# A change to a kernel

A Trainium2 kernel in Tile. Each change is traced through the code before it is run; then its result is given, and at the end why.

## The inputs

From the reference program:

~~~python
D_MODEL = 1024
BATCH = 1
SEQ = 1024
DEPTH = 1
GRID_W = 64
CTX_LEN = 256
S5_WIDTH = 512
S5_GROUP_CH = 16
S5_GROUPS = S5_WIDTH // S5_GROUP_CH
S5_STATE = 64
DT_MIN = 1e-3
DT_MAX = 1e-1
CONV_WIDTH = 512
CONV_K = 3
N_EXPERT_GROUPS = 4
EXPERTS_PER_GROUP = 8
N_EXPERTS = N_EXPERT_GROUPS * EXPERTS_PER_GROUP
EXPERT_FF = 512
TOP_K_IN_GROUP = 2
EXPERT_BLOCK = 128
IN_PROJ_WIDTH = S5_WIDTH + 3 * CONV_WIDTH + 2 * D_MODEL
ALPHA = (2.0 * DEPTH) ** 0.25
BETA = (8.0 * DEPTH) ** -0.25
LN_EPS = 1e-6
POS_BASE = 10000.0
kernel_name = 'hybrid_s5_shortconv_hmoe_prefix_block'
~~~

The reference program's inputs, by name, type and shape:

~~~text
x: float32 [1, 1024, 1024]
c: float32 [1, 1024]
ctx: float32 [1, 256, 1024]
c_ctx: float32 [1024]
w_ada: float32 [1, 1024, 6144]
b_ada: float32 [1, 6144]
w_in: float32 [1, 1024, 4096]
s5_log_dt_f: float32 [1, 32]
s5_a_re_f: float32 [1, 32, 64]
s5_a_im_f: float32 [1, 32, 64]
s5_b_re_f: float32 [1, 32, 64, 16]
s5_b_im_f: float32 [1, 32, 64, 16]
s5_c_re_f: float32 [1, 32, 16, 64]
s5_c_im_f: float32 [1, 32, 16, 64]
s5_log_dt_b: float32 [1, 32]
s5_a_re_b: float32 [1, 32, 64]
s5_a_im_b: float32 [1, 32, 64]
s5_b_re_b: float32 [1, 32, 64, 16]
s5_b_im_b: float32 [1, 32, 64, 16]
s5_c_re_b: float32 [1, 32, 16, 64]
s5_c_im_b: float32 [1, 32, 16, 64]
s5_d: float32 [1, 32, 16]
s5_w_glu_val: float32 [1, 512, 1024]
s5_w_glu_gate: float32 [1, 512, 1024]
conv_w: float32 [1, 3, 512]
conv_w_out: float32 [1, 512, 1024]
w_o: float32 [1, 1024, 1024]
ln1_g: float32 [1, 1024]
ln1_b: float32 [1, 1024]
router_w_group: float32 [1, 1024, 4]
router_b_group: float32 [1, 4]
router_w_expert: float32 [1, 1024, 32]
router_b_expert: float32 [1, 32]
exp_w_gate: float32 [1, 32, 1024, 512]
exp_w_up: float32 [1, 32, 1024, 512]
exp_w_down: float32 [1, 32, 512, 1024]
ln2_g: float32 [1, 1024]
ln2_b: float32 [1, 1024]
~~~

## The kernel

This version passes the check below. Parts that the changes do not touch are left out, as marked.

~~~python
import math
from itertools import count
from contextlib import ExitStack
import concourse.bass as bass
import concourse.tile as tile
from concourse import mybir
from concourse.masks import make_identity
from concourse._compat import with_exitstack
F32 = mybir.dt.float32
F32R = mybir.dt.float32r
BF16 = mybir.dt.bfloat16
I32 = mybir.dt.int32
AF = mybir.ActivationFunctionType
ALU = mybir.AluOpType
AX = mybir.AxisListType
PSUM = bass.MemoryType.PSUM
DRAM = bass.MemoryType.DRAM
P = 128
T = 1024
D = 1024
NT = T // P
NK = D // P
NE = 32
FF = 512
NPAIR = 16
CH = 8
NJ = T // CH
NJC = 32
ALPHA = 2.0 ** 0.25
EPS = 1e-6
SLOTS = 128
NB = 8
BIG = 128.0
HUGE = 1e30
MAGIC = 12582912.0
# ... lines 36 to 43 left out
def block_kernel(ctx: ExitStack, tc: tile.TileContext, I, out):
    nc = tc.nc
    V, S, G, PE = nc.vector, nc.scalar, nc.gpsimd, nc.tensor
    def pool(stack, name, bufs=1, **kw):
        return stack.enter_context(tc.tile_pool(name=name, bufs=bufs, reuse_waits="tile", **kw))
# ... lines 49 to 51 left out
    def dram(name, shape, dtype=F32):
        return scratch.tile(shape, dtype, tag=name, name=name)
    def sb(pl, name, shape, dtype=F32, **kw):
        return pl.tile(shape, dtype, tag=kw.pop("tag", name), name=name, **kw)
# ... lines 56 to 76 left out
    def split(hi, lo, src, eng=None):
        S.activation(hi, src, AF.Copy)
        (eng or V).tensor_tensor(lo, src, hi.bitcast(F32), op=ALU.subtract)
    def mm3(ps, a, b, first, last):
        PE.matmul(ps, a[0], b[0], start=first, stop=False)
        PE.matmul(ps, a[0], b[1], start=False, stop=False)
        PE.matmul(ps, a[1], b[0], start=False, stop=last)
    def ln_stats(pl, src):
        st = sb(pl, "st", [P, 2, 6])
        V.bn_stats(st[:, 0, :], src[:, 0:512])
        V.bn_stats(st[:, 1, :], src[:, 512:1024])
        mv = sb(pl, "mv", [P, 2])
        V.bn_aggr(mv, st)
        ve = sb(pl, "ve", [P, 1])
        V.tensor_scalar(ve, mv[:, 1:2], EPS, None, op0=ALU.add)
        rs = sb(pl, "rs", [P, 1])
        G.tensor_tensor(rs, ve, neghalf, op=ALU.pow)
        return mv[:, 0:1], rs
    mid = ExitStack()
    uj = sb(pool(mid, "uj"), "uj", [P, 32, CH, 16])
# ... lines 97 to 115 left out
    def prep_small(sp):
        sh = [P, 2, NPAIR]
        def t(name):
            return sb(sp, name, sh, bufs=1)
        sa = sb(sp, "sa", [P, 6, NPAIR], bufs=1)
        S.dma_start(sa, I["s5_a"])
# ... lines 122 to 126 left out
        def exp_to(o, x):
            V.tensor_scalar(x, x, 88.0, -87.0, op0=ALU.min, op1=ALU.max)
            yield
            V.tensor_scalar(kk, x, LOG2E, MAGIC, op0=ALU.mult, op1=ALU.add)
# ... lines 131 to 154 left out
        V.tensor_scalar(kk, th, INV2PI, MAGIC, op0=ALU.mult, op1=ALU.add)
        yield
        V.tensor_scalar(kk, kk, MAGIC, None, op0=ALU.subtract)
# ... lines 158 to 161 left out
        V.tensor_scalar(th, th, 0.5, None, op0=ALU.mult)
# ... lines 163 to 169 left out
        for n in range(5, 0, -1):
            sg = -1.0 if n % 2 else 1.0
            V.scalar_tensor_tensor(sn, sn, sg / math.factorial(2 * n + 1), t2, op0=ALU.add, op1=ALU.mult)
            yield
            V.scalar_tensor_tensor(cs, cs, sg / math.factorial(2 * n), t2, op0=ALU.add, op1=ALU.mult)
            yield
        V.scalar_tensor_tensor(t1, sn, 1.0, th, op0=ALU.add, op1=ALU.mult)
        yield
        V.tensor_scalar(cs, cs, 1.0, None, op0=ALU.add)
        yield
        V.scalar_tensor_tensor(sn, t1, 2.0, cs, op0=ALU.mult, op1=ALU.mult)
# ... lines 181 to 237 left out
        def bro(ap):
            return ap.unsqueeze(3).to_broadcast([P, 2, NPAIR, 16])
        bre, bim = sbm[:, 0:2], sbm[:, 2:4]
        for r, (x, y), op in ((0, (bre, bim), ALU.subtract), (1, (bim, bre), ALU.add)):
# ... lines 242 to 252 left out
    RW = {}
    def fetch(key, src, shape):
        RW[key] = sb(rawp, "raw", shape)
        ld(RW[key], src)
    PIECES = [x + 8 * y for x in range(8) for y in range(2)]
    XT = {}
    def load_x(key, src):
        XT[key] = sb(lp, "xt", [P, D], bufs=3)
        ld(XT[key], src)
# ... lines 262 to 267 left out
    def on_pe(n, w):
        for k in range(NK):
            PE.matmul(mt_ps[:, n, :], w[:, k, :], sc[:, k, :], start=(k == 0), stop=(k == NK - 1))
    def on_dve(n, w):
        acc = sb(lp, "acc", [P, 2, P])
        for k in range(NK):
            for v in range(2):
                if k == 0:
                    V.tensor_scalar(acc[:, v], w[:, 0, :], sc[:, 0, v:v + 1], None, op0=ALU.mult)
                else:
                    V.scalar_tensor_tensor(acc[:, v], w[:, k, :], sc[:, k, v:v + 1], acc[:, v], op0=ALU.mult, op1=ALU.add)
                yield
        for v in range(2):
            PE.matmul(mt_ps[:, n, v:v + 1], acc[:, v], ones, start=True, stop=True)
    small = prep_small(lp)
    for x, n in enumerate(PIECES):
        w = RW.pop(n)
        if x % 2 == 0:
            on_pe(n, w)
        else:
            for _ in on_dve(n, w):
                next(small, None)
        if x + 4 < len(PIECES):
            n = PIECES[x + 4]
            fetch(n, I["w_ada"][n], [P, NK, P])
        else:
            i = x + 4 - len(PIECES)
            fetch(("u", i), I["w_u"][i], [P, 2, 512])
# ... lines 296 to 298 left out
    for _ in small:
        pass
    bTb = bT.unsqueeze(2).to_broadcast([P, 16, 2])
    V.scalar_tensor_tensor(modT[:, 0:8], mt_ps[:, 0:8], 0.0, bTb[:, 0:8], op0=ALU.add, op1=ALU.add)
    V.scalar_tensor_tensor(modT[:, 8:16], mt_ps[:, 8:16], 1.0, bTb[:, 8:16], op0=ALU.add, op1=ALU.add)
    CO = T - 2 * P
    XN = {}
    def ln_a(key):
        xt = XT.pop(key)
        if type(key) is int:
            pp = sb(ps1, "pp", [P, 512])
            PE.matmul(pp, sel[:, key, :], cemb, start=True, stop=True)
            G.tensor_tensor(xt[:, 0:512], xt[:, 0:512], posr, op=ALU.add)
            V.tensor_add(xt[:, 512:1024], xt[:, 512:1024], pp)
            ld(xs_d[key], xt)
        mu, rs = ln_stats(lp, xt)
        XN[key] = sb(lp, "xn", [P, D])
        V.tensor_scalar(XN[key], xt, mu, rs, op0=ALU.subtract, op1=ALU.mult)
    def ln_b(key):
        xn = XN.pop(key)
        which, off = (0, key * P) if type(key) is int else (1, CO + key[1] * P)
        for q in range(2):
            pt = sb(ps1, "tp", [P, 4, P], bufs=3)
# ... lines 322 to 330 left out
            V.tensor_copy(a, tm)
            (G if q else V).tensor_tensor(b, tm, a.bitcast(F32), op=ALU.subtract)
    wuh = sb(wup, "wuh", [P, NK, 512], F32R)
    wul = sb(wup, "wul", [P, NK, 512], F32R)
    def split_u(i):
        split(wuh[:, 2 * i:2 * i + 2], wul[:, 2 * i:2 * i + 2], RW.pop(("u", i)), G)
    def gemm_x(i):
        pu = sb(ps1, "pu", [P, 512], bufs=2)
        for k in range(NK):
            mm3(pu, (hh[:, k, i * P:(i + 1) * P], hl[:, k, i * P:(i + 1) * P]), (wuh[:, k, :], wul[:, k, :]), k == 0, k == NK - 1)
        S.activation(uj[:, :, i, :], pu.rearrange("p (g c) -> p g c", c=16), AF.Copy)
    UT, UC = {}, {}
    def ctx_gemm(m):
        pu = sb(ps1, "pu", [P, 512], bufs=2)
        for k in range(NK):
            mm3(pu[:, 0:256], (wuh[:, k, m * P:(m + 1) * P], wul[:, k, m * P:(m + 1) * P]),
                (hh[:, k, CO:T], hl[:, k, CO:T]), k == 0, k == NK - 1)
        UT[m] = sb(lp, "ut", [P, 256])
        S.activation(UT[m], pu[:, 0:256], AF.Copy)
    def ctx_t1(m):
        UC[m] = sb(wup, "ucj", [NJC, 8, CH, 16], bufs=2)
        for q in range(2):
            pt = sb(ps1, "tp", [P, 4, P], bufs=3)
            for z in range(4):
                s_ = 4 * q + z
                PE.transpose(pt[0:NJC, z, :], UT[m][:, s_ * NJC:(s_ + 1) * NJC], ident)
            V.tensor_copy(UC[m][:, :, 4 * q:4 * q + 4, :].rearrange("p g s c -> p s g c"),
                          pt[0:NJC].rearrange("p s (g c) -> p s g c", c=16))
    def ctx_t2(m):
        pt = sb(ps1, "tp", [P, 512], bufs=3)
        for z in range(8):
            PE.transpose(pt[:, z * NJC:(z + 1) * NJC], UC[m][:, z].rearrange("p s c -> p (s c)"), ident[0:NJC, 0:NJC])
        split(uch[:, 8 * m:8 * m + 8], ucl[:, 8 * m:8 * m + 8], pt[:, 0:256].rearrange("p (a b) -> p a b", a=8))
    seq_x = [0, 1, ("c", 0), ("c", 1), 2, 3, 4, 5, 6, 7]
    src_x = [I["x"][k] if type(k) is int else I["ctx"][k[1]] for k in seq_x]
    load_x(seq_x[2], src_x[2])
    for i in range(4):
# ... lines 368 to 394 left out
    def ada_rest(q, pl, ps, tag, **kw):
# ... lines 396 to 401 left out
        pb = sb(ps, tag, [P, 512], **kw)
        PE.matmul(pb[0:1, 0:P], ones, acc, start=True, stop=True)
        br, mr = sb(pl, "br", [1, P]), sb(pl, "mr", [1, P])
        ld(br, I["b_ada"][0:1, 2048 + q * P:2048 + (q + 1) * P])
        V.tensor_add(mr, pb[0:1, 0:P], br)
        ld(mod_d[q // 8:q // 8 + 1, (q % 8) * P:(q % 8 + 1) * P], mr)
    def gemm_unit(u):
        w = sb(rawq, "raw", [P, NK, P])
        ld(w, I["w_r"][u])
        wh, wl = sb(wq, "wh", [P, NK, P], F32R), sb(wq, "wl", [P, NK, P], F32R)
        split(wh, wl, w, G)
        pg = [sb(ps2, f"g{n}", [P, 512], bufs=2) for n in range(2)]
        for n in range(2):
            for k in range(NK):
                mm3(pg[n], (wh[:, k, :], wl[:, k, :]), (hh[:, k, n * 512:(n + 1) * 512], hl[:, k, n * 512:(n + 1) * 512]),
                    k == 0, k == NK - 1)
        return pg
    def merge_unit(u):
        pg = gemm_unit(12 + u)
        for n in range(2):
            sg = sb(sgp, "sg", [P, 512])
            S.activation(sg, pg[n], AF.Sigmoid)
            S.dma_start(sig_d[u, :, n * 512:(n + 1) * 512], sg)
# ... lines 425 to 434 left out
    QN = 4
    full = [P, QN, CH, 16]
    def cmul(eng, n, q, tab, d, lo, a, b, c_, d_, op_re, op_im):
        sl = slice(QN * q, QN * q + QN)
        def pw(r):
            return tab[:, d, r, sl, lo:lo + CH].unsqueeze(3).to_broadcast(full)
        def mt(ap):
            return ap[:, sl].unsqueeze(2).to_broadcast(full)
        re, im, x, y = (sb(sp, f"c{n}{z}", full) for z in "rixy")
        eng.tensor_tensor(re, pw(0), mt(a), op=ALU.mult)
# ... lines 445 to 448 left out
        eng.tensor_tensor(im, im, y, op=op_im)
        return re, im
    def store(dst, hi, lo):
        for n, s_ in enumerate((hi, lo)):
            ld(dst(n), s_.bitcast(F32))
    def prep_v(q, d):
        tab, lo = (pd, 1) if d == 0 else (pa, 0)
        br, bi = bb[:, 0, d], bb[:, 1, d]
        vv = cmul(V, 0, q, tab, d, lo, br, bi, bi, br, ALU.subtract, ALU.add)
        for r in range(2):
            pt = sb(ps2, "t", [P, 4, P], bufs=4)
            for z in range(4):
                PE.transpose(pt[:, z, :], vv[r][:, z].rearrange("p a b -> p (a b)"), ident)
            svh, svl = sb(sp, "svh", [P, 8, 64], F32R, bufs=2), sb(sp, "svl", [P, 8, 64], F32R, bufs=2)
            split(svh, svl, pt.rearrange("p z (g n) -> p (z g) n", g=2))
            dr = (2 * d + r) * 64
            store(lambda n: w_d[n, 8 * q:8 * q + 8, :, dr:dr + 64].rearrange("g s n -> s g n"), svh, svl)
    def prep_r(q):
# ... lines 467 to 476 left out
        for z in range(QN):
            for n, (d, r) in enumerate(((0, 0), (0, 1), (1, 0), (1, 1))):
                PE.matmul(k0[:, z, :], bps[d][:, r, z, :], (scm[:, d] if r == 0 else ncim[:, d])[:, QN * q + z, :],
                          start=(n == 0), stop=(n == 3))
        dd = sb(sp, "dd", [32, QN, 16])
# ... lines 482 to 484 left out
        for d in range(2):
            tab, lo = (pa, 1) if d == 0 else (pd, 0)
            cr, ci, ni = scm[:, d], scm[:, 2 + d], ncim[:, d]
            rr = cmul(G if d else V, d, q, tab, d, lo, cr, ci, ni, cr, ALU.subtract, ALU.subtract)
            pk = sb(ps2, "t", [P, 4, P], bufs=4)
            for z in range(4):
                for r in range(2):
                    PE.matmul(pk[0:32, z, :], bps[d][:, r, z, :],
                              rr[r][:, z].rearrange("p a b -> p (a b)"), start=(r == 0), stop=(r == 1))
            dst = kk[:, :, 9:17, :] if d == 0 else kk[:, :, 0:8, :]
            S.activation(dst, pk[0:32].rearrange("p a (t c) -> p a t c", t=CH), AF.Copy)
            for r in range(2):
                rh, rl = (sb(sp, f"r{x}", [P, QN, P], F32R, bufs=2) for x in "hl")
                split(rh, rl, rr[r].rearrange("p q a b -> p q (a b)"), G if r else V)
                store(lambda n: r_d[n, sl, :, 2 * d + r, :].rearrange("q p t -> p q t"), rh, rl)
        kh, kl = (sb(sp, f"k{x}", [32, QN, 272], F32R) for x in "hl")
        split(kh, kl, kk.rearrange("p q t c -> p q (t c)"))
        store(lambda n: k_d[n, sl].rearrange("q p x -> p q x"), kh, kl)
    def prep_m():
        for s in range(CH):
            for n in range(2):
                ld(w_d[n, :, s * 16:(s + 1) * 16, 256:384],
                   k_d[n].rearrange("q (h c) x -> (q h) c x", h=2)[:, :, (8 - s) * 16:(16 - s) * 16])
# ... lines 508 to 521 left out
    def s5_in(pr):
# ... lines 523 to 534 left out
        for h in range(2):
            g = 2 * pr + h
            pv = sb(ps2, "t", [P, 512], bufs=4)
            mm3(pv[:, 0:384], (uh[:, h, :], ul[:, h, :]), (wh[:, h, :], wl[:, h, :]), True, True)
            S.activation(vj[:, :, h, :], pv[:, 0:256].rearrange("p (a b) -> p a b", a=4), AF.Copy)
            V.tensor_copy(uj[:, g].rearrange("p s c -> p (s c)"), pv[:, 256:384])
            pc = sb(ps2, "t", [P, 512], bufs=4)
            mm3(pc[0:NJC, 0:256], (uch[:, g, :], ucl[:, g, :]), (wh[:, h, 0:256], wl[:, h, 0:256]), True, True)
            V.tensor_copy(vjc[:, :, h, :], pc[0:NJC, 0:256].rearrange("p (a b) -> p a b", a=4))
        pv = sb(ps2, "t", [P, 4, P], bufs=4)
# ... lines 545 to 548 left out
        for d in range(2):
            for src, dst, n in ((pv, vs, NJ), (pc, vc, NJC)):
                s_ = src[:, 2 * d:2 * d + 2, :]
                o_ = dst[:, 1:n + 1, :].rearrange("p j (d r q) -> p d r q j", d=2, r=2)[:, d, :, pr, :]
                if n == NJ:
                    S.activation(o_, s_ if d == 0 else s_[:, :, ::-1], AF.Copy)
                else:
                    V.tensor_copy(o_, s_ if d == 0 else s_[:, :, ::-1])
    def scan_step(buf, i):
        cur = buf[:, i, :].rearrange("p (d r q) -> p d r q", d=2, r=2)
        new = buf[:, i + 1, :].rearrange("p (d r q) -> p d r q", d=2, r=2)
        a = sb(s5w, "sa1", [P, 2, 2, NPAIR], bufs=2)
        b = sb(s5w, "sa2", [P, 2, 2, NPAIR], bufs=2)
        V.tensor_tensor(a, cur, ca, op=ALU.mult)
        V.tensor_tensor(b, cur[:, :, ::-1, :], cb, op=ALU.mult)
        V.tensor_tensor(new, new, a, op=ALU.add)
        V.tensor_tensor(new, new, b, op=ALU.add)
    def conv_unit(m):
# ... lines 567 to 577 left out
        L = T - P
        V.scalar_tensor_tensor(ac[:, P:T], v[:, 0:L], w0, ac[:, P:T], op0=ALU.mult, op1=ALU.add)
        V.scalar_tensor_tensor(ac[:, 0:L], v[:, P:T], w2, ac[:, 0:L], op0=ALU.mult, op1=ALU.add)
        def edge(t_, t0):
            return t_[:, t0 * P:(t0 + 1) * P].rearrange("p (r j) -> p r j", j=8)
        a0, a7, v0, v7 = edge(ac, 0), edge(ac, 7), edge(v, 0), edge(v, 7)
        V.scalar_tensor_tensor(a0[:, :, 1:8], v7[:, :, 0:7], w0, a0[:, :, 1:8], op0=ALU.mult, op1=ALU.add)
# ... lines 585 to 630 left out
        py = sb(ps2, "t", [P, 512], bufs=4)[:, 0:256]
# ... lines 632 to 670 left out
    vals = sb(late, "vals", [P, NT, 2, 6], BF16)
    iota = sb(late, "iota", [P, 2 * P])
    bigp = pool(ctx, "big", NT)
    MG = [sb(bigp, "raw", [P, 2, NK, P], F32R) for _ in range(NT)]
    ph4 = ExitStack()
    vp = pool(ph4, "va", side="right")
    gw = pool(ph4, "gw", 2, side="right")
    gt = pool(ph4, "gt", 2, side="right")
    ps4 = pool(ph4, "ps4", space=PSUM)
    vh, vl = sb(vp, "vh", [P, 4, T], F32R), sb(vp, "vl", [P, 4, T], F32R)
    for m in range(4):
        vb = sb(gt, "vb", [P, T], bufs=1)
        ld(vb, vb_d[m])
        split(vh[:, m], vl[:, m], vb, G)
    for m in range(NK):
        ws = []
        for x, nm in enumerate(("w_val", "w_gate", "w_cout")):
            w = sb(gw, "gr", [P, 4, P], bufs=3)
            ld(w, I[nm][m])
            a, b = sb(gw, f"wh{x}", [P, 4, P], F32R), sb(gw, f"wl{x}", [P, 4, P], F32R)
            split(a, b, w, G)
            ws.append((a, b))
        for n in range(2):
            c = slice(n * 512, (n + 1) * 512)
            sga, sgb = sb(gt, "sga", [P, 512]), sb(gt, "sgb", [P, 512])
            ld(sga, sig_d[m, :, c])
            ld(sgb, sig_d[8 + m, :, c])
            po, pv, pg = (sb(ps4, t_, [P, 512], bufs=2) for t_ in ("po", "pv", "pg"))
            for ps_, (a, b), (rh, rl) in ((po, ws[2], (vh, vl)), (pg, ws[1], (yh, yl)), (pv, ws[0], (yh, yl))):
                for k in range(4):
                    mm3(ps_, (a[:, k, :], b[:, k, :]), (rh[:, k, c], rl[:, k, c]), k == 0, k == 3)
            sgm = sb(gt, "sgm", [P, 512])
            S.activation(sgm, pg, AF.Sigmoid)
            G.tensor_tensor(sgm, sgm, sga, op=ALU.mult)
            V.tensor_mul(sgb, po, sgb)
            V.tensor_mul(sga, pv, sgm)
            V.tensor_add(sga, sga, sgb)
            for z in range(4):
                split(MG[4 * n + z][:, 0, m, :], MG[4 * n + z][:, 1, m, :], sga[:, z * P:(z + 1) * P])
        ada_rest(16 + 2 * m, gt, ps4, "ab")
        ada_rest(17 + 2 * m, gt, ps4, "ab")
    OW = {}
    def fetch_o(i):
        OW[i] = sb(owp, "ow", [P, D])
        ld(OW[i], I["w_o"][i])
    for i in range(2):
        fetch_o(i)
    ld(g2, mod_d[0].partition_broadcast(P))
    ph4.close()
    yo.close()
    BATCHES = ((0, 4), (4, 2), (6, 1), (7, 1))
    POOL_LO = ((1, 1), (3, 1), (4, 1), (5, 1))
    ph5 = ExitStack()
    op = pool(ph5, "wo", side="right")
    o2 = pool(ph5, "o2", 2, side="right")
    q1 = pool(ph5, "rq", side="right")
    ps5 = pool(ph5, "ps5", space=PSUM)
    lg = sb(q1, "lg", [P, NT, 36])
    NX = 3
    gpool = pool(ctx, "gran")
    xgs = [sb(gpool, "xg0", [P, D])]
    G.memset(xgs[0], 0.0)
    hip, lop = pool(ctx, "hi", NK), pool(ctx, "lo", NK)
    def granule(dtype=F32R, x=0):
        a, b = (hip, lop) if x < NK else (hi2, lo2)
        return sb(a, "hi", [P, D], dtype), sb(b, "lo", [P, D], dtype)
    WO = [granule() for _ in range(NK)]
    for i in range(NK):
        w = OW.pop(i)
        (V if i % 2 else G).tensor_tensor(w, w, g2, op=ALU.mult)
        split(*WO[i], w)
        if i + 2 < NK:
            fetch_o(i + 2)
    bc = {}
    for n, nm in ((1, "sh2"), (2, "sc2")):
        bc[nm] = sb(op, nm, [P, D])
        ld(bc[nm], mod_d[n].partition_broadcast(P))
    V.tensor_scalar(bc["sc2"], bc["sc2"], 1.0, None, op0=ALU.add)
    ld(g2, mod_d[3].partition_broadcast(P))
    l1g, l1b = sb(op, "l1g", [P, D]), sb(op, "l1b", [P, D])
    ld(l1g, I["ln1_g"].partition_broadcast(P))
    ld(l1b, I["ln1_b"].partition_broadcast(P))
    rw = sb(op, "rw", [P, NK, 36])
    ld(rw, I["w_rt"])
    rb = sb(op, "rb", [P, 36])
    ld(rb, I["b_rt"].partition_broadcast(P))
    ii = sb(q1, "ii", [P, 2 * P], I32)
    G.iota(ii, [[1, 2 * P]], base=0, channel_multiplier=0)
    V.tensor_copy(iota, ii)
    i128 = sb(q1, "i128", [P, 8])
    V.tensor_scalar(i128, iota[:, 0:8], -BIG, None, op0=ALU.add)
    io8 = iota[:, 0:8]
    pid = sb(q1, "pid", [P, 1], I32)
    G.iota(pid, [[0, 1]], base=0, channel_multiplier=1)
    pidf = sb(q1, "pidf", [P, 1])
    V.tensor_copy(pidf, pid)
    lt = sb(q1, "lt", [P, P], BF16)
    V.tensor_scalar(lt, iota[:, 0:P], pidf, None, op0=ALU.is_gt)
    onb = sb(q1, "onb", [P, P], BF16)
    V.memset(onb, 1.0)
    mb = sb(q1, "mb", [P, NT, NE], BF16)
    V.tensor_scalar(vals[:, :, :, 0].rearrange("p a b -> p (a b)"), pidf.to_broadcast([P, 2 * NT]), 1.0, None, op0=ALU.add)
    V.tensor_copy(vals[:, :, :, 1], iota[:, 0:NT].unsqueeze(2).to_broadcast([P, NT, 2]))
    V.tensor_copy(vals[:, :, :, 2], iota[:, 0:2].unsqueeze(1).to_broadcast([P, NT, 2]))
    def pick(pl, i, eng=V):
        rr = sb(pl, "rr", [P, 2, 6, NE], BF16, bufs=2)
        return rr, eng.tensor_tensor(rr, k2[:, i].unsqueeze(2).to_broadcast([P, 2, 6, NE]),
                                   vals[:, i].unsqueeze(3).to_broadcast([P, 2, 6, NE]), op=ALU.mult)
    def place(pl, i, b0, rr, ps):
        oa = sb(pl, "oa", [P, 2, 2 * P], BF16, bufs=2)
        cols = iota.unsqueeze(1).to_broadcast([P, 2, 2 * P])
        pos = rank[:, i].unsqueeze(2).to_broadcast([P, 2, 2 * P])
        if b0:
            yield V.scalar_tensor_tensor(oa, cols, float(SLOTS * b0), pos, op0=ALU.add, op1=ALU.is_equal)
        else:
            yield V.tensor_tensor(oa, cols, pos, op=ALU.is_equal)
        for x in range(2):
            for b in range(2):
                PE.matmul(ps[b], oa[:, x, b * P:(b + 1) * P], rr[:, x].rearrange("p f e -> p (f e)"),
                          start=(i == 0 and x == 0 and b == 0), stop=(i == NT - 1 and x == 1 and b == 1))
    def decode(pl, ps, out, ints):
        for b in range(2):
            v = ps[b].rearrange("p (f e) -> p f e", f=6)
            u = sb(pl, f"u{b}", [P, 6, NE], bufs=1)
            V.tensor_copy(u, v)
            V.scalar_tensor_tensor(u[:, 0], u[:, 1], float(P), u[:, 0], op0=ALU.mult, op1=ALU.add)
            for dst in (out, ints) if ints is not None else (out,):
                V.tensor_scalar(dst[:, b, :, 0], u[:, 0], -1.0, None, op0=ALU.add)
            yield
            V.scalar_tensor_tensor(u[:, 2], u[:, 2], float(T), u[:, 0], op0=ALU.mult, op1=ALU.add)
            for dst in (out, ints) if ints is not None else (out,):
                V.tensor_scalar(dst[:, b, :, 1], u[:, 2], -1.0, None, op0=ALU.add)
            V.tensor_tensor(u[:, 3], u[:, 3], u[:, 4], op=ALU.add)
            V.tensor_tensor(out[:, b, :, 2], u[:, 3], u[:, 5], op=ALU.add)
    misc = sb(ps5, "misc", [P, 512])
    tabs = sb(ps5, "tabs", [P, 512])
    tabp = [tabs[:, b * 192:(b + 1) * 192] for b in range(2)]
    STOP = object()
    def route(i0, n, split_at=False):
        def t(name, *w):
            full_ = sb(q1, name, [P, 4] + list(w))
            return full_[:, 0:n]
        def bro(ap, w):
            return ap.to_broadcast([P, n, w])
        def first_max(src, w, mx, oh):
            io = i128[:, 0:w].unsqueeze(1).to_broadcast([P, n, w])
            tmp, idx = t(f"tmp{w}", w), t(f"idx{w}", 1)
            yield V.tensor_reduce(mx, src, axis=AX.X, op=ALU.max)
            yield V.tensor_tensor(tmp, src, bro(mx, w), op=ALU.is_equal)
            yield V.scalar_tensor_tensor(tmp, tmp, -BIG, io8[:, 0:w].unsqueeze(1).to_broadcast([P, n, w]), op0=ALU.mult, op1=ALU.add)
            yield V.tensor_reduce(idx, tmp, axis=AX.X, op=ALU.min)
            yield V.tensor_tensor(oh, io, bro(idx, w), op=ALU.is_equal)
        ts = slice(i0, i0 + n)
        gl, el = lg[:, ts, 0:4], lg[:, ts, 4:36]
        gm, go, m1, o1, m2, o2_ = t("gm", 1), t("go", 4), t("m1", 1), t("o1", 8), t("m2", 1), t("o2", 8)
        yield from first_max(gl, 4, gm, go)
        es4, es, e2 = t("es4", 4, 8), t("es", 8), t("e2", 8)
        yield V.tensor_tensor(es4, el.rearrange("p n (g e) -> p n g e", g=4), go.unsqueeze(3).to_broadcast([P, n, 4, 8]), op=ALU.mult)
        yield V.tensor_reduce(es, es4.rearrange("p n g e -> p n e g"), axis=AX.X, op=ALU.add)
        yield from first_max(es, 8, m1, o1)
        yield V.scalar_tensor_tensor(e2, o1, -HUGE, es, op0=ALU.mult, op1=ALU.add)
        yield from first_max(e2, 8, m2, o2_)
        for x, o_ in enumerate((o1, o2_)):
            yield V.tensor_tensor(k2[:, ts, x].rearrange("p n (g e) -> p n g e", g=4), go.unsqueeze(3).to_broadcast([P, n, 4, 8]),
                                  o_.unsqueeze(2).to_broadcast([P, n, 4, 8]), op=ALU.mult)
        yield V.tensor_tensor(mb[:, ts], k2[:, ts, 0], k2[:, ts, 1], op=ALU.add)
        pr = misc[:, 128:128 + 4 * NE].rearrange("p (n e) -> p n e", e=NE)
        ge, w1, w2, rs = t("ge", 4), t("w1", 2), t("w2", 2), t("rs", 1)
        yield V.tensor_tensor(ge, gl, bro(gm, 4), op=ALU.subtract)
        yield V.tensor_tensor(w1[:, :, 0:1], m2, m1, op=ALU.subtract)
        S.activation(ge, ge, AF.Exp)
        S.activation(w1[:, :, 1:2], w1[:, :, 0:1], AF.Exp)
        if split_at:
            yield None
            yield STOP
        for i in range(n):
            PE.matmul(pr[:, i, :], lt, mb[:, i0 + i, :], start=True, stop=(i0 + i == 0))
            for j in range(i0 + i):
                PE.matmul(pr[:, i, :], onb, mb[:, j, :], start=False, stop=(j == i0 + i - 1))
        if split_at:
            yield STOP
        k2r = t("k2r", 2, NE)
        yield V.tensor_tensor(k2r, k2[:, ts], pr[:, 0:n].unsqueeze(2).to_broadcast([P, n, 2, NE]), op=ALU.mult)
        yield V.tensor_reduce(rank[:, ts], k2r, axis=AX.X, op=ALU.add)
        yield V.memset(w1[:, :, 0:1], 1.0)
        yield V.tensor_reduce(rs, w1, axis=AX.X, op=ALU.add)
        gs = t("gs", 1)
        yield V.tensor_reduce(gs, ge, axis=AX.X, op=ALU.add)
        yield V.tensor_tensor(rs, rs, gs, op=ALU.mult)
        yield V.reciprocal(rs, rs)
        yield V.tensor_tensor(w1, w1, bro(rs, 2), op=ALU.mult)
        yield V.tensor_copy(vals[:, ts, :, 3], w1)
        yield V.tensor_tensor(w2, w1, vals[:, ts, :, 3], op=ALU.subtract)
        yield V.tensor_copy(vals[:, ts, :, 4], w2)
        yield V.tensor_tensor(vals[:, ts, :, 5], w2, vals[:, ts, :, 4], op=ALU.subtract)
    def tables(i0, n, eng):
        for i in range(i0, i0 + n):
            rr, op_ = pick(q1, i, eng)
            yield op_
            yield from place(q1, i, 0, rr, tabp)
    def affine(dst, src, mu, rs, gain, bias, eng):
        V.scalar_tensor_tensor(dst, src, mu, gain, op0=ALU.subtract, op1=ALU.mult)
        if eng is V:
            V.scalar_tensor_tensor(dst, dst, rs, bias, op0=ALU.mult, op1=ALU.add)
        else:
            S.activation(dst, dst, AF.Copy, scale=rs)
            G.tensor_tensor(dst, dst, bias, op=ALU.add)
    def gemm_o(i, mid=()):
        pm = [sb(ps5, f"pm{n}", [P, 512], bufs=2) for n in range(2)]
        for k in range(NK):
            if k == 5:
                for f in mid:
                    f()
            for n in range(2):
                mm3(pm[n], (MG[i][:, 0, k, :], MG[i][:, 1, k, :]),
                    [w[:, n * 512:(n + 1) * 512] for w in WO[k]], k == 0, k == NK - 1)
        return pm
    TT, X1, H2, XA_ = {}, {}, {}, {}
    def load_xa(i):
        XA_[i] = sb(owp, "ow", [P, D])
        ld(XA_[i], xs_d[i])
    def stats(src, out):
        st = sb(o2, "st", [P, 2, 6], bufs=4)
        for n in range(2):
            V.bn_stats(st[:, n, :], src[:, n * 512:(n + 1) * 512])
            yield
        mv = sb(o2, "mv", [P, 2], bufs=4)
        V.bn_aggr(mv, st)
        yield
        ve = sb(o2, "ve", [P, 1], bufs=4)
        V.tensor_scalar(ve, mv[:, 1:2], EPS, None, op0=ALU.add)
        yield
        rs = sb(o2, "rs", [P, 1], bufs=4)
        G.tensor_tensor(rs, ve, neghalf, op=ALU.pow)
        out.extend((mv[:, 0:1], rs))
    def stage_a(i, eng):
        pm = PM.pop(i)
        xa = XA_.pop(i)
        tt = sb(o2, "tt", [P, D])
        for n in range(2):
            c = slice(n * 512, (n + 1) * 512)
            V.scalar_tensor_tensor(tt[:, c], xa[:, c], ALPHA, pm[n], op0=ALU.mult, op1=ALU.add)
            yield
        o = []
        yield from stats(tt, o)
        X1[i] = sb(o2, "x1", [P, D])
        affine(X1[i], tt, *o, l1g, l1b, eng)
        yield
        ld(x1_d[i], X1[i])
    def stage_b(i, eng):
        x1 = X1.pop(i)
        o = []
        yield from stats(x1, o)
        h2 = H2[i] = sb(o2, "h2", [P, D])
        affine(h2, x1, *o, bc["sc2"], bc["sh2"], eng)
        yield
        ld(h2_d[i * P:(i + 1) * P, :], h2)
    def stage_c(i):
        ht = sb(o2, "ht", [P, NK, P], bufs=1)
        h2 = H2.pop(i)
        for q in range(2):
            pt = sb(ps5, "tp", [P, 4, P], bufs=2)
            for z in range(4):
                PE.transpose(pt[:, z, :], h2[:, (4 * q + z) * P:(4 * q + z + 1) * P], ident)
            S.activation(ht[:, 4 * q:4 * q + 4], pt, AF.Copy)
        pl = misc[:, 36 * (i % 3):36 * (i % 3) + 36]
        for k in range(NK):
            PE.matmul(pl, ht[:, k, :], rw[:, k, :], start=(k == 0), stop=(k == NK - 1))
        return pl
    def logits(i, pl):
        V.tensor_add(lg[:, i, :], pl, rb)
        yield
    def chain(*gens):
        for g in gens:
            yield from g
    def weave(main, side, lead=0):
        for _ in range(lead):
            next(main, None)
        live = [main, side]
        while live:
            for g in list(live):
                if next(g, live) is live:
                    live.remove(g)
    RAW = {}
    seq = [8 * (x % 4) + x // 4 for x in range(NE)]
    order = []
    for e in range(NE + 1):
        order += [(e, 0), (e, 1), (e - 1, 4), (e - 1, 5), (e, 2), (e, 3)]
    ahead = iter([x for x in order if 0 <= x[0] < NE])
    def dma_w():
        x = next(ahead, None)
        if x is not None:
            RAW[x] = sb(bigp, "raw", [P, 2 * D])
            ld(RAW[x], I["w_exp"][seq[x[0]], x[1]])
    mw = ExitStack()
    mw.enter_context(tc.manual_schedule())
    GR = []
    SP = {}
    gi = count(NK)
    def first_hi(x):
        i, n = divmod(x, 2)
        GR.append(granule())
        S.activation(GR[x][0], RAW[0, i][:, n * D:(n + 1) * D], AF.Copy)
    def first_lo(x, eng):
        i, n = divmod(x, 2)
        eng.tensor_tensor(GR[x][1], RAW[0, i][:, n * D:(n + 1) * D], GR[x][0].bitcast(F32), op=ALU.subtract)
        SP[0, i, n] = GR[x]
    load_xa(0)
    PM = {}
    none = iter(())
    PL = {}
    def until_stop(g):
        for x in g:
            if x is STOP:
                return
            yield x
    def put_c(i):
        PL[i] = stage_c(i)
    r0 = route(0, 4, True)
    for s in range(NT):
        if s + 1 < NT:
            load_xa(s + 1)
        mid = [lambda i=s - 2: put_c(i)] if s >= 2 else []
        if s == 6:
            mid.append(lambda: [x for x in until_stop(r0)])
        PM[s] = gemm_o(s, mid)
        if s > 0:
            dma_w()
        m = []
        if s >= 1:
            m.append(stage_a(s - 1, V))
        if s >= 2:
            m.append(logits(s - 2, PL[s - 2]))
        if s >= 1:
            m.append(stage_b(s - 1, V if s == 7 else G))
        weave(chain(*m), until_stop(r0) if s == 5 else none, 8)
        if s == 6:
            for _ in r0:
                pass
    dma_w()
    pl6 = stage_c(6)
    for x in range(4):
        first_hi(x)
    weave(chain(stage_a(7, V), stage_b(7, V)), chain(logits(6, pl6), route(4, 3), tables(0, 4, G), tables(4, 3, V)), 7)
    for x in range(2):
        first_lo(x, G)
    pl7 = stage_c(7)
    for x in range(4, 8):
        first_hi(x)
    weave(chain(logits(7, pl7), route(7, 1), tables(7, 1, V)), none)
    dec = decode(q1, tabp, tbf, tbi)
    next(dec)
    for _ in dec:
        pass
    pc = misc[:, 128:128 + NE]
    for i in range(NT):
        PE.matmul(pc, onb, mb[:, i, :], start=(i == 0), stop=(i == NT - 1))
    V.tensor_scalar(nbi, pc, 127.0, None, op0=ALU.add)
    V.tensor_scalar(nbi, nbi, 7, None, op0=ALU.logical_shift_right)
    V.tensor_reduce(nbm, nbi, axis=AX.X, op=ALU.max)
    by_seq = nbi.rearrange("p (g m) -> p m g", g=4)
    nbs = sb(q1, "nbs", [P, NE], I32)
    V.tensor_copy(nbs.rearrange("p (m g) -> p m g", g=4), by_seq)
    V.tensor_tensor(nbp[:, 0:NE - 1], nbs[:, 0:NE - 1], nbs[:, 1:NE], op=ALU.max)
    ph5.close()
    mg.close()
    mo = ExitStack()
    psm = pool(mo, "psm", space=PSUM)
    xgp = pool(mo, "xg", side="right")
    ws_ = ExitStack()
    wk = pool(ws_, "wk", side="right")
    hi2, lo2 = pool(mo, "hi2", 2), pool(mo, "lo2", 2)
    xos = [sb(xgp, f"xo{i}", [P, D]) for i in range(2)]
    xgs += [sb(xgp, f"xg{i}", [P, D]) for i in range(1, NX)]
    def spl(e, i, parts=(0, 1), refill=True):
        if e >= NE:
            return
        for n in parts:
            a, b = granule(x=next(gi) % (NK + 2))
            split(a, b, RAW[e, i][:, n * D:(n + 1) * D], G if (i, n) in POOL_LO else V)
            SP[e, i, n] = (a, b)
        if 1 in parts:
            del RAW[e, i]
            if refill:
                dma_w()
    def piece(e, i, k, n):
        z, w = n * k // D, n * k % D
        return tuple(t_[:, w:w + n] for t_ in SP[e, i, z])
    def gather(xg, e, b):
        if e < NE:
            G.indirect_dma_start(out=xg, out_offset=None, in_=h2_d,
                                 in_offset=bass.IndirectOffsetOnAxis(ap=tbi[:, b, seq[e], 0:1], axis=0),
                                 bounds_check=T - 1, oob_is_err=False)
    def xhalf(xg, q, nm="x"):
        x = q if nm == "x" else 0
        xh, xl = sb(wk, f"{nm}h{x}", [P, 4, P], F32R), sb(wk, f"{nm}l{x}", [P, 4, P], F32R)
        pt = sb(psm, "tp", [P, 4, P], bufs=2)
        for z in range(4):
            PE.transpose(pt[:, z, :], xg[:, (4 * q + z) * P:(4 * q + z + 1) * P], ident)
        split(xh, xl, pt)
        return xh, xl
    def part(e, q, o, xs, ps_):
        for z in range(4):
            mm3(ps_, (xs[0][:, z, :], xs[1][:, z, :]), piece(e, 2 * q + o, z, FF), q == 0 and z == 0, q == 1 and z == 3)
    def act(pgu, nm="sg"):
        sg = sb(wk, nm, [P, FF])
        S.activation(sg, pgu[0], AF.Silu)
        V.tensor_mul(sg, sg, pgu[1])
        return sg
    def hsplit(hf, a="hh", b="hl"):
        a, b = sb(wk, a, [P, 4, P], F32R), sb(wk, b, [P, 4, P], F32R)
        pt = sb(psm, "tp", [P, 4, P], bufs=2)
        for k in range(4):
            PE.transpose(pt[:, k, :], hf[:, k * P:(k + 1) * P], ident)
        split(a, b, pt)
        return a, b
    def down(e, hs, py):
        for k in range(4):
            w = piece(e, 4 + k // 2, k % 2, D)
            for n in range(2):
                c = slice(n * 512, (n + 1) * 512)
                mm3(py[n], (hs[0][:, k, :], hs[1][:, k, :]), (w[0][:, c], w[1][:, c]), k == 0, k == 3)
    def emit(py, e, b):
        yt = sb(wk, "yt", [P, D])
        for n in range(2):
            c = slice(n * 512, (n + 1) * 512)
            V.scalar_tensor_tensor(yt[:, c], py[n], tbf[:, b, seq[e], 2:3], g2[:, c], op0=ALU.mult, op1=ALU.mult)
        G.indirect_dma_start(out=y_d, out_offset=bass.IndirectOffsetOnAxis(ap=tbi[:, b, seq[e], 1:2], axis=0),
                             in_=yt, in_offset=None, bounds_check=2 * T - 1, oob_is_err=False)
    def over(e, q, banks):
        xs = xhalf(xos[e % 2], q, "o")
        for o in range(2):
            part(e, q, o, xs, banks[o])
    full = xgs[0][:, 0:NB * NE * 3].rearrange("p (b e f) -> p b e f", b=NB, e=NE)
    def more(e, banks):
        sh = sb(wk, "shift", [P, NB - 2, 3])
        V.tensor_copy(tbf[:, 1, seq[e], :], full[:, 2, seq[e], :])
        V.tensor_copy(tbi[:, 1, seq[e], :], full[:, 2, seq[e], :])
        V.tensor_copy(sh[:, 0:NB - 3], full[:, 3:NB, seq[e], :])
        V.tensor_copy(full[:, 2:NB - 1, seq[e], :], sh[:, 0:NB - 3])
        gather(xos[0], e, 1)
        def tr(src, nm, n):
            o = sb(wk, nm, [P, 4, P])
            pt = sb(psm, "tp", [P, 4, P], bufs=2)
            for z in range(4):
                PE.transpose(pt[:, z, :], src[:, (4 * n + z) * P:(4 * n + z + 1) * P], ident)
            S.activation(o, pt, AF.Copy)
            return o
        for q in range(2):
            xt = tr(xos[0], "xf", q)
            for o in range(2):
                for z in range(4):
                    PE.matmul(banks[o], xt[:, z, :], wf[2 * (2 * q + o) + z // 2][:, (z % 2) * FF:(z % 2 + 1) * FF],
                              start=(q == 0 and z == 0), stop=(q == 1 and z == 3))
        ht = tr(act(banks, "so"), "xf", 0)
        for k in range(4):
            for n in range(2):
                PE.matmul(ybank[n], ht[:, k, :], wf[8 + k][:, n * 512:(n + 1) * 512],
                          start=(k == 0), stop=(k == 3))
        emit(ybank, e, 1)
    NBV = {}
    def get_nb(e):
        if e not in NBV:
            NBV[e] = load_nb(e)
        return NBV[e]
    def load_pair(e):
        return nc.values_load(nbp[0:1, e:e + 1], min_val=0, max_val=NB)
    def load_nb(e):
        return nc.values_load(nbi[0:1, seq[e]:seq[e] + 1] if e >= 0 else nbm[0:1, :], min_val=0, max_val=NB)
    GU = [[sb(psm, f"{x}{i}", [P, FF]) for x in "gu"] for i in range(2)]
    ybank = [sb(psm, f"y{n}", [P, 512]) for n in range(2)]
    gather(xgs[0], 0, 0)
    for x in xgs[1:] + xos:
        G.memset(x, 0.0)
    for e in range(1, NX):
        gather(xgs[e], e, 0)
    for x in range(2, 8):
        first_lo(x, V if x < 6 else G)
    for i in range(4):
        del RAW[0, i]
        dma_w()
    for e in range(2):
        nb = get_nb(e)
        with tc.If(nb > 1):
            gather(xos[e], e, 1)
    XA = xhalf(xgs[0], 0)
    XB = xhalf(xgs[0], 1)
    gather(xgs[0], NX, 0)
    for o in range(2):
        part(0, 0, o, XA, GU[0][o])
    nb = get_nb(0)
    with tc.If(nb > 1):
        over(0, 0, GU[1])
    spl(1, 0)
    for e in range(NE):
        nxt = e + 1 < NE
        A, B = GU[e % 2], GU[(e + 1) % 2]
        part(e, 1, 0, XB, A[0])
        if nxt:
            XA = xhalf(xgs[(e + 1) % NX], 0)
        part(e, 1, 1, XB, A[1])
        spl(e + 1, 1)
        with tc.If(get_nb(e) > 1):
            over(e, 1, B)
            sgo = act(B, "so")
        sg = act(A)
        spl(e, 4)
        if nxt:
            part(e + 1, 0, 0, XA, B[0])
        hs = hsplit(sg)
        spl(e, 5)
        if nxt:
            XB = xhalf(xgs[(e + 1) % NX], 1)
            gather(xgs[(e + 1) % NX], e + 1 + NX, 0)
            part(e + 1, 0, 1, XA, B[1])
        with tc.If((load_pair(e) if nxt else get_nb(e)) > 1):
            with tc.If(get_nb(e) > 1):
                h_ = hsplit(sgo, "oh0", "ol0")
                banks = [sb(psm, "tp", [P, 512], bufs=2) for _ in range(2)]
                down(e, h_, banks)
                emit(banks, e, 1)
            if nxt:
                with tc.If(get_nb(e + 1) > 1):
                    over(e + 1, 0, A)
        down(e, hs, ybank)
        spl(e + 1, 2)
        spl(e + 1, 3)
        emit(ybank, e, 0)
        spl(e + 2, 0)
        if e + 2 < NE:
            with tc.If(get_nb(e + 2) > 1):
                gather(xos[e % 2], e + 2, 1)
    XL = []
    for i in range(4):
        XL.append(sb(bigp, "raw", [P, 2, D]))
        ld(XL[i], x1_d[2 * i:2 * i + 2].rearrange("t p d -> p t d"))
    l2 = sb(bigp, "raw", [P, 2, D])
    ld(l2[:, 0], I["ln2_g"].partition_broadcast(P))
    ld(l2[:, 1], I["ln2_b"].partition_broadcast(P))
    wf = sum([list(granule(F32)) for _ in range(6)], [])
    nbx = load_nb(-1)
    with tc.If(nbx > 2):
        tp = [ybank[0][:, b * 192:(b + 1) * 192] for b in range(2)]
        for b0 in range(2, NB, 2):
            for i in range(NT):
                rr, _ = pick(wk, i)
                for _ in place(wk, i, b0, rr, tp):
                    pass
            for _ in decode(wk, tp, full[:, b0:b0 + 2], None):
                pass
        for e in range(NE):
            nb = load_nb(e)
            with tc.If(nb > 2):
                for i in range(12):
                    ld(wf[i], I["w_exp"][seq[e], i // 2, :, (i % 2) * D:(i % 2 + 1) * D])
                with tc.For_i(2, nb, 1):
                    more(e, GU[0])
    mw.close()
    ws_.close()
    tl_ = pool(mo, "tail", 2, side="right")
    for i in range(NT):
        ys_ = granule(F32)
        for n, y in enumerate(ys_):
            ld(y, y_d[n * T + i * P:n * T + (i + 1) * P, :])
        xa = XL[i // 2][:, i % 2]
        ya, x2 = sb(tl_, "ya", [P, D]), sb(tl_, "x2", [P, D])
        G.tensor_tensor(ya, ys_[0], ys_[1], op=ALU.add)
        V.scalar_tensor_tensor(ya, xa, ALPHA, ya, op0=ALU.mult, op1=ALU.add)
        mu, rs = ln_stats(tl_, ya)
        affine(x2, ya, mu, rs, l2[:, 0], l2[:, 1], V)
        S.dma_start(out[i], x2)
    mo.close()
def _layout(inputs):
    import numpy as np
    f = {k: np.asarray(v) for k, v in inputs.items()}
    c = np.ascontiguousarray
    o = {}
    o["x"] = c(f["x"][0].reshape(NJ, CH, D).transpose(1, 0, 2))
    o["ctx"] = c(f["ctx"][0].reshape(NJC, CH, D).transpose(1, 0, 2).reshape(2, P, D))
    o["cvec"] = c(np.stack([f["c"][0].reshape(NK, P), f["c_ctx"].reshape(NK, P)], -1).transpose(1, 0, 2))
    o["w_ada"] = c(f["w_ada"][0].reshape(NK, P, 48, P).transpose(2, 1, 0, 3))
    o["b_ada"] = c(f["b_ada"])
    o["b_adaT"] = c(f["b_ada"][0, :2048].reshape(16, P).T)
    w = f["w_in"][0]
    o["w_u"] = c(w[:, :512].reshape(4, 2, P, 512).transpose(0, 2, 1, 3))
    o["w_r"] = c(w[:, 512:].reshape(NK, P, 28, P).transpose(2, 1, 0, 3))
    def hn(a):
        return a.reshape((NPAIR, P) + a.shape[2:]).swapaxes(0, 1)
    a = []
    for nm in ("s5_a_re", "s5_a_im"):
        a += [hn(f[f"{nm}_{d}"][0]) for d in "fb"]
    a += [hn(np.repeat(f[f"s5_log_dt_{d}"][0][:, None], 64, 1)) for d in "fb"]
    o["s5_a"] = c(np.stack(a, 1))
    o["s5_b"] = c(np.stack([hn(f[f"s5_b_{r}_{d}"][0]) for r in ("re", "im") for d in "fb"], 1))
    o["s5_c"] = c(np.stack([hn(f[f"s5_c_{r}_{d}"][0].transpose(0, 2, 1)) for r in ("re", "im") for d in "fb"], 1))
    o["s5_d"] = c(f["s5_d"][0].reshape(NPAIR, 32).T)
    o["conv_w"] = c(f["conv_w"][0].reshape(3, 4, P).transpose(2, 0, 1))
    for n, k in (("w_val", "s5_w_glu_val"), ("w_gate", "s5_w_glu_gate"), ("w_cout", "conv_w_out")):
        o[n] = c(f[k][0].reshape(4, P, NK, P).transpose(2, 1, 0, 3))
    o["w_o"] = c(f["w_o"][0].reshape(NK, P, D))
    for n in ("ln1_g", "ln1_b", "ln2_g", "ln2_b"):
        o[n] = c(f[n][0])
    o["w_rt"] = c(np.concatenate([f["router_w_group"][0], f["router_w_expert"][0]], 1).reshape(NK, P, 36).transpose(1, 0, 2))
    o["b_rt"] = c(np.concatenate([f["router_b_group"][0], f["router_b_expert"][0]]))
    ex = np.empty((NE, 6, P, 2048), f["exp_w_gate"].dtype)
    for x, n in enumerate(("exp_w_gate", "exp_w_up")):
        ex[:, x:4:2] = f[n][0].reshape(NE, 2, 4, P, FF).transpose(0, 1, 3, 2, 4).reshape(NE, 2, P, 2048)
    ex[:, 4:6] = f["exp_w_down"][0].reshape(NE, 2, 2, P, D).transpose(0, 1, 3, 2, 4).reshape(NE, 2, P, 2048)
    o["w_exp"] = ex
    q = D // 4
    omega = (1.0 / (np.float32(10000.0) ** (np.arange(q, dtype=np.float32) / np.float32(q)))).astype(np.float32)
    r = np.arange(16, dtype=np.float32)[:, None] * omega
    cl = np.arange(64, dtype=np.float32)[:, None] * omega
    o["posr"] = c(np.repeat(np.concatenate([np.sin(r), np.cos(r)], -1), 8, 0))
    o["cemb"] = np.concatenate([np.sin(cl), np.cos(cl)], -1)
    sel = np.zeros((64, CH, NJ), np.float32)
    for s in range(CH):
        sel[8 * (np.arange(NJ) % 8) + s, s, np.arange(NJ)] = 1.0
    o["sel"] = sel
    o["eye"] = np.concatenate([np.eye(16, dtype=np.float32)] * 2)
    return o
def _build(nc, arrays):
    I = {n: nc.dram_tensor(f"in_{n}", a.shape, mybir.dt.from_np(a.dtype), kind="ExternalInput").ap()
         for n, a in arrays.items()}
    out = nc.dram_tensor("out_0", (NT, P, D), F32, kind="ExternalOutput").ap()
    with tile.TileContext(nc) as tc:
        block_kernel(tc, I, out)
def kernel(**inputs):
    import numpy as np
    import concourse.bacc as _bacc
    from concourse.bass_utils import run_bass_kernel_spmd as _run
    arrays = _layout(inputs)
    nc = _bacc.Bacc("TRN2", target_bir_lowering=False, num_devices=1)
    _build(nc, arrays)
    r = _run(nc, [{f"in_{n}": a for n, a in arrays.items()}], core_ids=[0])
    o = r.results[0]["out_0"]
    return np.ascontiguousarray(o.transpose(1, 0, 2)).reshape(1, T, D)
~~~

## The check

Each version is built for the chip and then run in the instruction-level simulator with its race detector on. The run must end, and the outputs must be finite and agree with the reference within bounds. A version can fail by a data race, a semaphore race, a deadlock, NaN or inf, wrong values, a read of memory that it has not written, or a refusal by the build. The simulator fills memory that was never written with NaN and refuses most reads of bytes that still belong to an earlier tile. Tile gives a tile its slot at its first write; tiles of one tag take their slots in the order in which the code first writes them, while other ready work may be reordered; a deadlock over slots is found when the kernel is built. The race detector takes semaphore waits and drains, with what follows from them, as order. Queue order serves between TensorE's matmuls and transposes, except in the row-tile case below; on another engine it does not order a compute instruction's write after an earlier compute instruction's read, whatever the distance. It also counts as data races, when nothing orders them, two engines on one PSUM bank and 32-partition quadrant, reads included; two matmuls from different row tiles of one tiling mode into one bank and quadrant; and two Pool instructions in which different Q7 cores both read or both write the same 16 partitions, the cores being counted from each operand's start partition. A wait on an engine's compute instruction covers its earlier compute instructions. Most reads of SBUF or PSUM bytes last written under another tensor's name are refused, padding included.

## Change 1, to the kernel above

~~~diff
--- before.py
+++ after.py
@@ -808,8 +808,8 @@
     STOP = object()
     def route(i0, n, split_at=False):
         def t(name, *w):
-            full_ = sb(q1, name, [P, 4] + list(w))
-            return full_[:, 0:n]
+            m = min(n, 2) if n < 3 else 4
+            return sb(q1, f"{name}_{m}", [P, m] + list(w))[:, 0:n]
         def bro(ap, w):
             return ap.to_broadcast([P, n, w])
         def first_max(src, w, mx, oh):
@@ -1011,13 +1011,18 @@
     pl6 = stage_c(6)
     for x in range(4):
         first_hi(x)
-    weave(chain(stage_a(7, V), stage_b(7, V)), chain(logits(6, pl6), route(4, 3), tables(0, 4, G), tables(4, 3, V)), 7)
-    for x in range(2):
-        first_lo(x, G)
+    r1 = route(4, 3, True)
+    weave(chain(stage_a(7, V), stage_b(7, V)), chain(logits(6, pl6), until_stop(r1)), 7)
     pl7 = stage_c(7)
     for x in range(4, 8):
         first_hi(x)
-    weave(chain(logits(7, pl7), route(7, 1), tables(7, 1, V)), none)
+    for x in range(3):
+        first_lo(x, G)
+    weave(chain(logits(7, pl7), route(7, 1)), chain(until_stop(r1), r1, tables(0, 4, G), tables(4, 3, V)))
+    for _ in tables(7, 1, V):
+        pass
+    for x in range(3, 5):
+        first_lo(x, G)
     dec = decode(q1, tabp, tbf, tbi)
     next(dec)
     for _ in dec:
@@ -1139,13 +1144,12 @@
         return nc.values_load(nbi[0:1, seq[e]:seq[e] + 1] if e >= 0 else nbm[0:1, :], min_val=0, max_val=NB)
     GU = [[sb(psm, f"{x}{i}", [P, FF]) for x in "gu"] for i in range(2)]
     ybank = [sb(psm, f"y{n}", [P, 512]) for n in range(2)]
-    gather(xgs[0], 0, 0)
     for x in xgs[1:] + xos:
         G.memset(x, 0.0)
-    for e in range(1, NX):
+    for e in range(NX):
         gather(xgs[e], e, 0)
-    for x in range(2, 8):
-        first_lo(x, V if x < 6 else G)
+    for x in range(5, 8):
+        first_lo(x, V if x < 7 else G)
     for i in range(4):
         del RAW[0, i]
         dma_w()
~~~

### Trace

1. The hunks in order.
 - `route`'s `t`: tags in pool `q1` (one slot each) become `{name}_{m}`, where m is 4 for n of 3 or 4 and 1 for n=1. The shape becomes `[P, m, ...]`.
 - After `first_hi(0..3)`: `r1 = route(4, 3, True)` runs to its first STOP beside stage_a(7)/stage_b(7). Then come `stage_c(7)`, `first_hi(4..7)` and `first_lo(0..2, G)`. A second weave holds `route(7, 1)` against the rest of r1 and `tables(0..6)`. After it come `tables(7)` and `first_lo(3..4, G)`. PSUM touched by the second weave and `tables(7)`: `misc` and `tabs`.
 - Gather of `xgs[0]` moves behind the memsets of the other xg/xo tiles. `first_lo(5..7)` follows, with 5 and 6 on V and 7 on G.

2. Tags and shapes. For route(0,4) and route(4,3), `m` is 4, so both use `gm_4`, `k2r_4` and so on, with `[:, 0:3]` for the second. For route(7,1), `min(1, 2)` is 1, so it uses `gm_1` with shape `[P,1,1]`, `es4_1` with `[P,1,4,8]` and `k2r_1` with `[P,1,2,32]`. Every view the body takes (`bro(mx, w)`, `w1[:, :, 0:1]`, `go.unsqueeze(3)`) has the same shape as a slice of a four-row tile. Could two names collide, such as `es` at m=4 with `es4`? `es_4` differs from `es4_4` and `es4_1`, and the other q1 tags (`lg`, `rr`, `oa`, `u0`) end in no such suffix.

3. Why separate tags matter: r1 still holds `ge_4`, `w1_4` and `k2r_4` while route(7,1) writes its own. With one shared one-slot tag, route(7,1)'s first writes would be emitted before r1's last reads of the older tile. The `_1` tags remove that. r0 shares the `_4` tags with r1, but `if s == 6: for _ in r0: pass` exhausts r0 before r1's lazy body starts. Within r1, `tmp8_4` is taken twice, and the first is last read by the `idx` reduce and has no reader after the second is written. No slot cycle results.

4. Space. Growth per partition, padded to 32 B: seventeen small tags × 32 = 544, `es4_1` 128, `k2r_1` 256, in all 928 B. The printed part of this phase:
 - `bigp` 65,536; hi and lo 65,536; xg0 4,096; vals and iota 1,216: 136,384.
 - `wo`: 16,384 + 1,152 + 160 = 17,696.
 - `o2`: tt/x1/h2 24,576, ht 4,096, small 640 = 29,312.
 - `q1` before: 8,544 fixed + 2,656 for the `_4` tags = 11,200.

 That makes 194,592, and 195,520 after the change. `owp` (two slots at least, 8,192) and `g2` (4,096) bring it to 207,808. k2, rank, the tables, nbi/nbp and ident are declared in unseen lines; a likely 2.7 to 4 KiB gives about 210,500 to 211,900. The Trainium skill's SBUF page leaves about 208 KiB, 212,992 B. The sum appears to fit by one or two KiB, but the full total cannot be formed from printed lines. This remains a small risk.

5. First weave. `until_stop(r1)` emits everything up to the two Exp activations, then `yield None`, then STOP ends the wrapper. Does `yield None` end weave early? The test is `next(g, live) is live`; None is not `live`, so it goes on. Returning from the wrapper leaves r1 suspended, since name `r1` still refers to it. By then `mb[:, 4:7]` and `k2[:, 4:7]` are written, and both weave sides are drained.

6. Second weave, trip 1. Main: `logits(7, pl7)` adds from misc columns 36..71. Side: the new `until_stop(r1)` resumes r1, which emits the `pr` matmuls into misc columns 128..223. The second STOP ends the wrapper, and chain enters r1 itself, whose first yield is the `k2r` multiply reading `pr[:, 0:3]`. Can the PE hit misc's bank while V reads `pl7`? The PSUM page warns of such collisions, but both are the one tile `misc`, and Tile makes two engines wait on a bank of one tensor.

7. Middle trip. route(7,1) writes the same columns 128..159 by `PE.matmul(pr[:, 0, :], lt, mb[:, 7, :], start=True, ...)`, after some 24 yields. r1's only read of `pr` was emitted in trip 1, so the overwrite is a tracked write after read. Its operands `mb[:, 0..6]` come from r0 and step 5. Does `start=True` wipe an open sum? In misc the `pl7` chain was complete in `stage_c(7)`, and r1's chains closed before trip 1 ended, TensorE writes landing in issue order. Table sums sit in `tabs`, another bank.

8. Tables accumulation. Only `i == 0 and x == 0 and b == 0` has start; `b == 1` columns then find clear bits and overwrite. tables(0,4), (4,3) run in the side chain, and tables(7,1) after the weave, so order 0..7 holds and `stop` falls at i=7. `vals[:, 4:7, :, 3:6]` is written by r1's tail before tables(4,3); `vals[:, 7]` by route(7,1) before tables(7,1). `rr` and `oa` rotate through two slots in the same order. `decode` and the `pc` matmuls into misc 128..159 come later still, after `k2r_1` has read.

9. `first_lo`. All x from 0 to 7 appear once: 0–2, 3–4, 5–7. `lo` tiles are first written in the order `granule()` made them, and the slots come from WO, last read in `gemm_o(7)`, already emitted. Is `RAW[0, i]` still present for x=7? `del RAW[0, i]` follows the last call. `SP[0, i, n]` is complete before `part(0, ...)`. Emission order on G, V, S and PE only looks back to earlier-emitted producers, so no wait cycle appears.

10. Gathers. `xgs[0]` was zeroed by `G.memset(xgs[0], 0.0)` before `hip`, so out-of-range rows still read zero. `xgs[1]` and `xgs[2]` are memset before their gathers as earlier. `range(NX)` covers 0, 1, 2; `xgs[0]` is gathered before `xhalf(xgs[0], 0)` transposes it. The memsets wait for the freed `owp` and ph5 tiles, whose accessors need nothing from the gather.

11. Weighing. Dataflow is the same values in another order. The riskiest new access is route(7,1)'s `pr` overwrite in misc beside r1; it closes with r1's `k2r` multiply being emitted in the first trip. What remains is the 928 B of SBUF against a partly unseen total. The forecast is a pass.

Verdict before the run: it passes the check (chance of passing: 82 in 100).

### Result

The version passed the check.

## Why change 1 passed

A near version read memory that it had not written, or went out of bounds:

~~~text
RuntimeError: Attempt to read data for psum tensor tabs_7828 (id: 355) accessed memory that's potentially conflicting with
  - po_7621 (line 55, id: 349)
~~~

From that version to this one:

~~~diff
--- before.py
+++ after.py
@@ -1019,5 +1019,5 @@
     for x in range(3):
         first_lo(x, G)
-    weave(chain(logits(7, pl7), route(7, 1)), chain(until_stop(r1), r1, tables(4, 3, V), tables(0, 4, G)))
+    weave(chain(logits(7, pl7), route(7, 1)), chain(until_stop(r1), r1, tables(0, 4, G), tables(4, 3, V)))
     for _ in tables(7, 1, V):
         pass
~~~

It holds because `weave(chain(logits(7, pl7), route(7, 1)), chain(until_stop(r1), r1, tables(0, 4, G), tables(4, 3, V)))` adds tiles 0 to 6 in order, and `tables(7, 1, V)` follows the weave. `place` sets `start=(i == 0 and x == 0 and b == 0)`, so one matmul alone opens the sums in `tabs`, and it must be the first in that bank. The PSUM page gives the rule: a matmul with the flag clears the written-bits of the whole bank over the quadrants it writes, and one without it adds where a bit is set.

The near version differs only by putting `tables(4, 3, V)` ahead of `tables(0, 4, G)`. Its first table matmul, with i=4, then has no start and adds onto bytes that `tabs` never wrote. The message reports exactly such a read of `tabs_7828` over `po_7621`, a tile of the closed `ps4` pool. It names no instruction, so i=4 is likely. Had it gone on, the later i=0 start would have cleared the bits and the next writes replaced the sums of tiles 4 to 6 (not run).

Beside this, the `_1` tags separate `route(7, 1)` from the suspended `r1`, whose `k2r` multiply reads `pr` before `route(7, 1)` writes those columns of `misc`.

On a chip. No chip run of this version is shown, and a pass in the simulator leaves that open.

The trace in hindsight. One claim of step 3 is false. It says that with a shared one-slot tag the first writes of `route(7, 1)` would be emitted before the last reads of `r1`, but in the printed weave `r1` last reads `ge`, `w1` and `k2r` in trips 5, 10 and 2, and `route(7, 1)` first writes its own in trips 23, 24 and 25, so the `_1` tags are not what keeps that order. The other steps hold. Step 8 decided it: only i=0 has start, and the order 0 to 7 holds. It did not spell out what another order would do, and step 11 ranked the `pr` overwrite in `misc` as the riskiest access, though the near run failed in `tabs`. Recounted and right: 928 B of growth (544 + 128 + 256), the 2,656 B of `_4` tags, the 195,520 B subtotal, and the 24 yields before the `pr` matmul of `route(7, 1)`. Step 4 guessed the unseen tiles at 2.7 to 4 KiB; the pass settles that the total fits, not that figure. The pass also closes the doubts about slot cycles and `misc` in the checker.

To carry over. When calls that add to one PSUM bank are rearranged and only one of them carries `start`, check that this matmul is still the first emitted into the bank.
